# A change to a kernel

A Trainium2 kernel in Tile for eight cores. Each change is traced through the code before it is run; then its result is given, and at the end why.

## The inputs

From the reference program:

~~~python
D_MODEL = 1024
BATCH = 1
SEQ = 512
DEPTH = 1
HEAD_DIM = 64
D_PLE = 256
A_WIDTH = D_MODEL // 2
A_HEADS = A_WIDTH // HEAD_DIM
MOBA_BLOCK = 256
MOBA_TOPK = 3
Q_BLOCK = 128
REL_BUCKETS = 32
REL_MAX_DIST = 128
B_WIDTH = D_MODEL // 4
POOL_WINDOWS = (2, 4, 8, 16)
B_GROUPS = len(POOL_WINDOWS)
B_GROUP = B_WIDTH // B_GROUPS
C_WIDTH = D_MODEL // 4
C_HEADS = C_WIDTH // HEAD_DIM
SGU_CHUNK = 128
D_MIX = A_WIDTH + B_WIDTH + C_WIDTH
IN_WIDTHS = (A_WIDTH,) * 4 + (B_WIDTH,) * 2 + (C_WIDTH,) * 3
D_IN = sum(IN_WIDTHS)
EPS = 1e-6
NEG = -1e30
kernel_name = "hybrid_moba_pool_sgu_trunk"
_drawn_inputs = setup_float32
def setup_float32(seed: int = 0) -> dict:
    key = jax.random.key(0)
    ks = jax.random.split(key, 14)
    f32 = jnp.float32
    T = SGU_CHUNK
    return {
        'x': jax.random.normal(ks[0], (BATCH, SEQ, D_MODEL), f32),
        'p': jax.random.normal(ks[1], (DEPTH, BATCH, SEQ, D_PLE), f32),
        'norm_g': 1.0 + 0.1 * jax.random.normal(ks[2], (DEPTH, D_MODEL), f32),
        'w_in': jax.random.normal(ks[3], (DEPTH, D_MODEL, D_IN), f32) * D_MODEL ** -0.5,
        'w_out': jax.random.normal(ks[4], (DEPTH, D_MIX, D_MODEL), f32) * D_MIX ** -0.5,
        'rel_bias': 0.5 * jax.random.normal(ks[5], (REL_BUCKETS, A_HEADS), f32),
        'pool_w': jax.random.normal(ks[6], (DEPTH, B_GROUPS, B_GROUP, B_GROUP), f32) * B_GROUP ** -0.5,
        'pool_scale': 1.0 + 0.1 * jax.random.normal(ks[7], (DEPTH, B_WIDTH), f32),
        'sgu_w': jax.random.normal(ks[8], (DEPTH, C_HEADS, T, T), f32) * T ** -0.5,
        'sgu_b': 1.0 + 0.1 * jax.random.normal(ks[9], (DEPTH, C_HEADS, T), f32),
        'ple_w': jax.random.normal(ks[10], (DEPTH, D_PLE, D_MODEL), f32) * D_PLE ** -0.5,
        'ple_gate_w': jax.random.normal(ks[11], (DEPTH, D_MODEL, D_MODEL), f32) * D_MODEL ** -0.5,
        'final_g': 1.0 + 0.1 * jax.random.normal(ks[12], (D_MODEL,), f32),
    }
def setup_float32(seed=0):
    import zlib
    import numpy as np
    out = dict(_drawn_inputs(seed))
    spreads = {}
    factors = {}
    for name, (base, spread) in spreads.items():
        noise = np.random.default_rng([zlib.crc32(name.encode()), seed]).standard_normal(out[name].shape)
        drawn = base * np.exp(spread * noise) if base else spread * noise
        out[name] = __import__('jax').numpy.asarray(drawn.astype(out[name].dtype))
    for name, factor in factors.items():
        out[name] = (out[name] * factor).astype(out[name].dtype)
    return out
def setup_inputs():
    return {k: jnp.asarray(v).astype(jnp.bfloat16) for k, v in setup_float32(0).items()}
~~~

## The kernel

This version passes the check below.

~~~python
import math
import numpy as np
import concourse.bass as bass
from concourse import mybir
from concourse.libnrt import PhysicalAddress, get_dma_mask_from_physical, logical_to_physical_core_id
BF = mybir.dt.bfloat16
F32 = mybir.dt.float32
ACT = mybir.ActivationFunctionType
OP = mybir.AluOpType
AX = mybir.AxisListType
GROUPS = [list(range(8))]
CORES = ("core_a", "core_b", "hbm")
PAIRS = ("core_a", "core_b")
NEG = -1.0e30
EPS = 1e-6
WINDOWS = (2, 4, 8, 16)
def input_shard_spec():
    return {
        "x": (None, PAIRS, None),
        "norm_g": (None, "hbm"),
        "p": (None, None, PAIRS, None),
        "rel_bias": (None, CORES),
        "w_out": (None, None, "hbm"),
        "ple_w": (None, None, "hbm"),
        "ple_gate_w": (None, None, "hbm"),
        "final_g": ("hbm",),
        "pool_scale": (None, CORES),
        "pool_w": (None, PAIRS, None, "hbm"),
        "sgu_w": (None, PAIRS, None, None),
        "sgu_b": (None, PAIRS, None),
    }
def _bf16(a):
    import ml_dtypes
    return np.ascontiguousarray(np.asarray(a, np.float32).astype(ml_dtypes.bfloat16))
def _bucket(n):
    n = np.asarray(n)
    nf = np.maximum(n, 1).astype(np.float32)
    large = 16 + (np.log(nf / np.float32(16)) / np.float32(math.log(8.0)) * np.float32(16)).astype(np.int32)
    return np.where(n < 16, n, np.minimum(large, 31))
def _constants():
    ident = np.eye(128, dtype=np.float32)
    oh = np.zeros((32, 256), np.float32)
    oh[_bucket(255 - np.arange(256)), np.arange(256)] += 1.0
    oh[31] -= 1.0
    band = np.zeros((4, 128, 384), np.float32)
    s, t = np.arange(128)[:, None], np.arange(128)[None, :]
    for i, w in enumerate(WINDOWS):
        inside = (t - s >= 0) & (t - s < w)
        band[i, :, 0:128] = inside / np.minimum(t + 1.0, w) - (s == t)
        band[i, :, 128:256] = inside / w - (s == t)
        band[i, :, 256:384] = (t + 128 - s < w) / w
    tril = (t >= s).astype(np.float32)
    return ident, oh, band, tril
def _route(arm, rank):
    me = int(arm) % 128
    phys = logical_to_physical_core_id(arm.logical - arm.logical % 8 + rank)
    mask = 0xFFFF if phys == me else get_dma_mask_from_physical(me, phys)
    return phys % 8, PhysicalAddress.from_phys(phys).rid, mask
def _count(mask):
    return bin(mask).count("1")
def _arrivals(arm, dst, senders=range(8)):
    base = arm.logical - arm.logical % 8
    to = logical_to_physical_core_id(base + dst)
    total = 0
    for r in senders:
        frm = logical_to_physical_core_id(base + r)
        total += 16 if frm == to else _count(get_dma_mask_from_physical(frm, to))
    return total
def kernel(tc, ins, outs):
    nc = tc.nc
    ident_np, oh_np, band_np, tril_np = _constants()
    cb_d = nc.inline_tensor(_bf16(np.concatenate([ident_np, tril_np, ident_np[::-1]], 1)), name="c_bf")
    oh_d = nc.inline_tensor(_bf16(oh_np), name="c_oh")
    band_d = nc.inline_tensor(_bf16(band_np.reshape(4 * 128, 384)), name="c_band")
    zero = np.zeros_like(ident_np)
    im_d = nc.inline_tensor(_bf16(np.stack([np.concatenate(m, 1) for m in ((ident_np, zero), (zero, ident_np))])), name="c_im")
    out = outs[0]
    w_in = ins["w_in"]
    E = mybir.EngineType
    from contextlib import ExitStack
    with ExitStack() as st:
        sb = st.enter_context(tc.sbuf_pool(name="sb", bufs=1))
        ps = st.enter_context(tc.psum_pool(name="ps", bufs=1))
        st.enter_context(tc.manual_schedule(engines={E.PE, E.Activation, E.DVE, E.SP, E.Pool}))
        def T(name, shape, dt=BF):
            return sb.tile(shape, dt, name=name)
        def bank(name, tag, shape, dt=F32):
            return ps.tile(shape, dt, name=name, tag=tag, bufs=1)
        cb = T("cb", [128, 384])
        ident, tril, flip = cb[:, 0:128], cb[:, 128:256], cb[:, 256:384]
        rows = T("rows", [4, 128])
        xo = T("xo", [128, 2, 512])
        im = T("im", [128, 2, 128])
        Wq = T("Wq", [128, 8, 128])
        Wt = T("Wt", [128, 8, 128])
        Wvc = T("Wvc", [128, 8, 32])
        Wx = T("Wx", [128, 8, 64])
        Wg = T("Wg", [128, 8, 128])
        relb = T("relb", [32, 1])
        oh = T("oh", [32, 256])
        band = T("band", [128, 384])
        wp = T("wp", [64, 32])
        psc = T("psc", [64, 32])
        ws = T("ws", [128, 128])
        bs = T("bs", [128, 128])
        po = T("po", [128, 256])
        wo = T("wo", [128, 8, 512])
        wg = T("wg", [128, 8, 512])
        wple = T("wple", [128, 2, 512])
        fgr = T("fgr", [1, 512])
        Bf = T("Bf", [128, 256])
        grow = T("grow", [1, 384])
        OB = T("OB", [128, 8, 512])
        SQ = T("SQ", [128, 8, 2], F32)
        wv4 = w_in[0, :, 0:2048].rearrange("(k p) (b c) -> p k b c", p=128, b=4)
        w32 = w_in[0, :, 2304:3328].rearrange("(k p) (b c) -> p k b c", p=128, b=4)
        wpl = w_in[0, :, 2048:2304].rearrange("(k p) c -> p k c", p=128)
        w_out = ins["w_out"][0]
        warm = T("warm", [128, 512])
        tab = T("tab", [1, 8])
        seed = T("seed", [1, 8])
        nc.vector.memset(seed[:], 0.0)
        nc.vector.memset(warm[:], 0.0)
        def keep_warm(n, tag):
            junk = bank(f"junk{tag}{n}", tag, [128, 512])
            for _ in range(n):
                nc.tensor.matmul(junk[:], lhsT=warm[:, 0:128], rhs=warm[:], start=True, stop=True)
        xof = xo[:].rearrange("p h c -> p (h c)")
        xcut = 704
        nc.sync.dma_start(out=xof[:, 0:xcut], in_=ins["x"][0, :, 0:xcut])
        nc.scalar.dma_start(out=xof[:, xcut:], in_=ins["x"][0, :, xcut:])
        pid = nc.sync.partition_id()
        hf = pid % 2
        nc.sync.dma_start(out=im[:], in_=im_d[bass.ds(hf, 1)].rearrange("a p (m c) -> (a p) m c", m=2))
        nc.scalar.activation(tab[:], seed[:], ACT.Sqrt)
        nc.scalar.dma_start(out=rows[:], in_=ins["norm_g"][0].rearrange("(k p) -> k p", p=128))
        nc.scalar.dma_start(out=cb[:], in_=cb_d[:, :])
        nc.sync.dma_start(out=Wx[:], in_=wpl[:, :, bass.ds((pid // 2) * 64, 64)])
        nc.sync.dma_start(out=Wvc[:], in_=w32[:, :, 2, bass.ds(pid * 32, 32)])
        nc.sync.dma_start(out=Wq[:, :, 0:64], in_=wv4[:, :, 0, bass.ds(pid * 64, 64)])
        nc.sync.dma_start(out=Wq[:, :, 64:128], in_=wv4[:, :, 1, bass.ds(pid * 64, 64)])
        nc.gpsimd.dma_start(out=relb[:], in_=ins["rel_bias"][:, :])
        nc.gpsimd.dma_start(out=oh[:], in_=oh_d[:, :])
        nc.gpsimd.memset(grow[:], NEG)
        mhalf = T("mhalf", [128, 8], F32)
        eps = T("eps", [128, 1], F32)
        ones_b = T("ones_b", [1, 128])
        ones_z = T("ones_z", [128, 128])
        AU = T("AU", [128, 4, 64])
        VM = T("VM", [128, 4, 192])
        vn = T("vn", [128, 4, 32])
        qT = T("qT", [128, 512])
        kT = T("kT", [128, 512])
        nc.vector.memset(OB[:], 0.0)
        nc.vector.memset(SQ[:], 0.0)
        keep_warm(6, "b7")
        sq = T("sq", [128, 1024])
        ss = T("ss", [128, 2], F32)
        nc.scalar.activation(sq[:, 0:xcut], xof[:, 0:xcut], ACT.Square, scale=1.0 / 32, accum_out=ss[:, 0:1])
        nc.vector.scalar_tensor_tensor(
            sq[:, xcut:], xof[:, xcut:], 1.0 / 1024, xof[:, xcut:], op0=OP.mult, op1=OP.mult, accum_out=ss[:, 1:2]
        )
        nc.vector.tensor_scalar(ss[:, 1:2], ss[:, 1:2], EPS, None, op0=OP.add)
        rt = T("rt", [128, 1], F32)
        nc.scalar.activation(rt[:], ss[:, 0:1], ACT.Sqrt, bias=ss[:, 1:2])
        gT = T("gT", [128, 4], F32)
        rr = T("rr", [128, 1], F32)
        nc.vector.reciprocal(rr[:], rt[:])
        pv9 = bank("pv9", "b3", [128, 4], BF)
        nc.tensor.transpose(pv9[:], rows[:], cb[0:4, 0:4])
        dg = T("dg", [128, 2, 128])
        nc.vector.tensor_scalar(dg[:], im[:], rr[:], None, op0=OP.mult)
        nc.scalar.activation(tab[:], warm[0:1, 0:8], ACT.Exp)
        nc.vector.tensor_copy(gT[:], pv9[:])
        xn = [T(f"xn{a}", [128, 2, 128]) for a in range(2)]
        xg = [T(f"xg{a}", [128, 8, 2, 128]) for a in range(2)]
        for a in range(2):
            pxo = bank(f"pxo{a}", f"b{a}", [128, 2, 128])
            for k in range(2):
                for h in range(2):
                    nc.tensor.matmul(
                        pxo[:, k, :], lhsT=xo[:, h, (2 * a + k) * 128 : (2 * a + k + 1) * 128], rhs=dg[:, h, :], start=(h == 0), stop=(h == 1)
                    )
            nc.vector.tensor_tensor(
                xn[a][:], pxo[:], gT[:, 2 * a : 2 * a + 2].unsqueeze(2).broadcast_to([128, 2, 128]), op=OP.mult
            )
        with tc.collective(replica_groups=GROUPS, shared_outs=[g[:] for g in xg], sems=2) as cc:
            for a in range(2):
                n = cc.remote_dma_broadcast_einops(
                    xg[a][:].rearrange("p r k t -> p r (k t)"),
                    xn[a][:].rearrange("p k t -> p (k t)"),
                    remote_sem=cc.sems[a],
                    repeat="R p f -> S p R f",
                )
            for a in range(2):
                cc.wait_inc(cc.sems[a], n, acquire=[xg[a][:]])
        nc.gpsimd.dma_start(out=wp[:], in_=ins["pool_w"][0, 0])
        nc.gpsimd.dma_start(out=psc[:], in_=ins["pool_scale"][0:1, :].broadcast_to([64, 32]))
        pg = bank("pg", "b2", [1, 256])
        nc.tensor.matmul(pg[:], lhsT=relb[:], rhs=oh[:], start=True, stop=True)
        nc.scalar.copy(grow[:, 0:256], pg[:])
        gd = nc.dram_tensor("gd", [1, 384], BF, kind="Internal")
        nc.sync.dma_start(out=gd[:, :], in_=grow[:])
        nc.gpsimd.tensor_copy(Wt[0:1, 0, 32:33], xn[1][0:1, 0, 0:1])
        base = gd[:, :]
        nc.sync.dma_start(out=Bf[:], in_=bass.AP(base.tensor, base.offset, [[1, 128], [1, 256]]))
        nc.sync.dma_start(out=Wt[:, :, 32:64], in_=w32[:, :, 1, bass.ds(pid * 32, 32)])
        nc.sync.dma_start(out=Wt[:, :, 64:128], in_=wv4[:, :, 2, bass.ds(pid * 64, 64)])
        nc.sync.dma_start(out=Wg[:, :, 0:64], in_=wv4[:, :, 3, bass.ds(pid * 64, 64)])
        nc.sync.dma_start(out=Wg[:, :, 64:96], in_=w32[:, :, 0, bass.ds(pid * 32, 32)])
        nc.sync.dma_start(out=Wg[:, :, 96:128], in_=w32[:, :, 3, bass.ds(pid * 32, 32)])
        nc.sync.dma_start(out=ws[:], in_=ins["sgu_w"][0, 0])
        nc.sync.dma_start(out=band[:], in_=band_d[bass.ds((pid // 2) * 128, 128), :])
        nc.gpsimd.memset(mhalf[:], -0.5)
        nc.gpsimd.memset(eps[:], EPS)
        nc.gpsimd.memset(ones_b[:], 1.0)
        nc.gpsimd.memset(ones_z[:], 0.0)
        nc.gpsimd.memset(ones_z[0:1, :], 1.0)
        nc.gpsimd.memset(bs[:], 0.0)
        nc.sync.dma_start(out=bs[0:1, :], in_=ins["sgu_b"][0])
        nc.gpsimd.memset(qT[64:128, :], 0.0)
        nc.gpsimd.memset(kT[64:128, :], 0.0)
        nc.gpsimd.memset(VM[:, :, 64:128], 0.0)
        wps = T("wps", [64, 32])
        nc.gpsimd.tensor_tensor(wps[:], wp[:], psc[:], op=OP.mult)
        pwx = bank("pwx", "b6", [64, 8, 128], BF)
        for k in range(8):
            nc.tensor.transpose(pwx[:, k, :], Wx[:, k, :], ident)
        WxT = T("WxT", [64, 8, 128])
        nc.scalar.copy(WxT[:], pwx[:])
        keep_warm(4, "b7")
        pwf = bank("pwf", "b5", [128, 8, 32])
        for k in range(8):
            nc.tensor.matmul(pwf[:, k, :], lhsT=WxT[:, k, :], rhs=wps[:], start=True, stop=True)
        nc.vector.tensor_copy(Wt[:, :, 0:32], pwf[:])
        order = (0, 1, 4, 5, 2, 3, 6, 7)
        def xk(k):
            return xg[k % 4 // 2][:].rearrange("p (i h) k t -> p h k i t", h=2)[:, k // 4, k % 2]
        def proj(p_, W, n):
            k = order[n]
            nc.tensor.matmul(p_[:], lhsT=W[:, k, :], rhs=xk(k)[:, :, :], start=(n == 0), stop=(n == 7))
        def proj_tok(p_, W, i):
            for n, k in enumerate(order):
                nc.tensor.matmul(p_[:, i, :], lhsT=xk(k)[:, i, :], rhs=W[:, k, :], start=(n == 0), stop=(n == 7))
        S = [bank(f"S{i}", f"b{i}", [128, 512]) for i in range(4)]
        pqk = [bank(f"pqk{a}", t, [128, 256]) for a, t in enumerate(("b4", "b7"))]
        def proj_qk(n):
            k = order[n]
            for a in range(2):
                nc.tensor.matmul(pqk[a][:], lhsT=Wq[:, k, :], rhs=xk(k)[:, 2 * a : 2 * a + 2, :], start=(n == 0), stop=(n == 7))
        pvc = bank("pvc", "b5", [128, 4, 32])
        def proj_vc(ns):
            for i in range(4):
                for n in ns:
                    k = order[n]
                    nc.tensor.matmul(pvc[:, i, :], lhsT=xk(k)[:, i, :], rhs=Wvc[:, k, :], start=(n == 0 and i == 0), stop=(n == 7 and i == 3))
        for n in range(4):
            proj_qk(n)
        proj_vc(range(4))
        for n in range(4, 8):
            proj_qk(n)
        proj_vc(range(4, 8))
        for i in (3, 2, 1, 0):
            a, w = max(i - 1, 0) * 128, (i + 1) * 128
            nc.tensor.matmul(S[i][:, a:w], lhsT=flip, rhs=Bf[:, 256 - (w - a) : 256], start=True, stop=False)
        ptok = bank("ptok", "b6", [128, 4, 128])
        nc.vector.tensor_scalar(qT[0:64, 256:512], pqk[1][0:64, :], 0.125, None, op0=OP.mult)
        nc.scalar.copy(kT[0:64, 0:256], pqk[0][64:128, :])
        nc.vector.tensor_copy(kT[0:64, 256:512], pqk[1][64:128, :])
        nc.scalar.mul(qT[0:64, 0:256], pqk[0][0:64, :], 0.125)
        bst = T("bst", [128, 4, 6], F32)
        for i in range(4):
            nc.vector.bn_stats(bst[:, i, :], pvc[:, i, :])
        BST = T("BST", [128, 8, 24], F32)
        with tc.collective(replica_groups=GROUPS, shared_outs=[BST[:]], sems=1) as cc:
            (sem,) = cc.sems
            n = cc.remote_dma_broadcast_einops(BST[:], bst[:].rearrange("p a b -> p (a b)"), remote_sem=sem, repeat="R p f -> S p R f")
            cc.wait_inc(sem, n, acquire=[BST[:]])
        nc.gpsimd.tensor_copy(wo[0:1, 0, 0:1], bst[0:1, 0, 0:1])
        nc.sync.dma_start(out=wo[0:64, :, :], in_=w_out[0:512, :].rearrange("(k p) n -> p k n", p=64))
        nc.sync.dma_start(out=wo[64:96, :, :], in_=w_out[512:768, :].rearrange("(k p) n -> p k n", p=32))
        nc.sync.dma_start(out=wo[96:128, :, :], in_=w_out[768:1024, :].rearrange("(k p) n -> p k n", p=32))
        nc.sync.dma_start(out=po[:], in_=ins["p"][0, 0])
        nc.sync.dma_start(out=wple[:], in_=ins["ple_w"][0].rearrange("(k p) n -> p k n", p=128))
        nc.sync.dma_start(out=fgr[:], in_=ins["final_g"][:].unsqueeze(0))
        wgv = ins["ple_gate_w"][0].rearrange("(s k p) n -> s p k n", s=2, p=128)
        nc.sync.dma_start(out=wg[:, 0:4, :], in_=wgv[bass.ds(hf, 1)].rearrange("s p k n -> (s p) k n"))
        vcs = T("vcs", [128, 4, 32])
        nc.scalar.copy(vcs[:], pvc[:])
        P, D, PT = [None] * 4, [None] * 4, [None] * 4
        rs = T("rs", [128, 4], F32)
        ri = T("ri", [128, 4], F32)
        nm = T("nm", [128, 4], F32)
        def scores(i):
            n = (i + 1) * 128
            a = max(i - 1, 0) * 128
            q = qT[:, i * 128 : (i + 1) * 128]
            nc.tensor.matmul(S[i][:, a:n], lhsT=q, rhs=kT[:, a:n], start=False, stop=True)
            if a:
                nc.tensor.matmul(S[i][:, 0:a], lhsT=q, rhs=kT[:, 0:a], start=True, stop=True)
        def normalize(i):
            nc.vector.reciprocal(ri[:, i : i + 1], rs[:, i : i + 1])
            D[i] = T(f"D{i}", [128, (i + 1) * 128])
            nc.vector.tensor_scalar(D[i][:], P[i][:], ri[:, i : i + 1], None, op0=OP.mult)
        def probs_t(i):
            n = (i + 1) * 128
            pt = bank(f"PTp{i}", f"b{i}", [128, 512], BF)
            for j in range(i + 1):
                nc.tensor.transpose(pt[:, j * 128 : (j + 1) * 128], D[i][:, j * 128 : (j + 1) * 128], ident)
            PT[i] = T(f"PT{i}", [128, n])
            (nc.scalar.copy if i in (3, 1) else nc.vector.tensor_copy)(PT[i][:], pt[:, 0:n])
        def mix(i):
            py[i] = bank(f"py{i}", f"b{i}", [128, 128])
            o = py[i][:]
            for j in range(i + 1):
                nc.tensor.matmul(o, lhsT=VM[:, j, 0:128], rhs=PT[i][:, j * 128 : (j + 1) * 128], start=(j == 0), stop=False)
            nc.tensor.matmul(o, lhsT=VM[:, i, 64:192], rhs=ident, start=False, stop=True)
        py = [None] * 4
        def reduce(i):
            nc.vector.reduce_max(nm[:, i : i + 1], S[i][:, 0 : (i + 1) * 128], axis=AX.X, negate=True)
        def expo(i):
            n = (i + 1) * 128
            P[i] = T(f"P{i}", [128, n])
            nc.scalar.activation(P[i][:], S[i][:, 0:n], ACT.Exp, bias=nm[:, i : i + 1], accum_out=rs[:, i : i + 1])
        for i in (3, 2, 1, 0):
            scores(i)
            reduce(i)
            expo(i)
        th = T("th", [128, 512])
        sg = T("sg", [128, 512])
        pgt = {}
        gtok = (slice(0, 128), slice(128, 512))
        def gates(a, ns):
            if a not in pgt:
                pgt[a] = bank(f"pgt{a}", ("b5", "b4")[a], [128, (128, 384)[a]])
            for n in ns:
                k = order[n]
                nc.tensor.matmul(
                    pgt[a][:], lhsT=Wg[:, k, :], rhs=xk(k)[:, 0:1] if a == 0 else xk(k)[:, 1:4], start=(n == 0), stop=(n == 7)
                )
        def silu_th(a):
            nc.scalar.activation(th[:, gtok[a]], pgt[a][:], ACT.Tanh, scale=0.5)
        def silu_mul(a):
            nc.vector.scalar_tensor_tensor(sg[:, gtok[a]], th[:, gtok[a]], 1.0, pgt[a][:], op0=OP.add, op1=OP.mult)
        for i in range(3):
            proj_tok(ptok, Wt, i)
        normalize(3)
        mv = T("mv", [128, 4, 2], F32)
        for i in range(4):
            nc.vector.bn_aggr(mv[:, i, :], BST[:, :, 6 * i : 6 * i + 6])
        normalize(2)
        vare = T("vare", [128, 4], F32)
        nc.vector.tensor_scalar(vare[:], mv[:, :, 1], EPS, None, op0=OP.add)
        rstd = T("rstd", [128, 4], F32)
        nc.gpsimd.tensor_tensor(rstd[:], vare[:], mhalf[:, 0:4], op=OP.pow)
        vd = T("vd", [128, 4, 32], F32)
        nc.gpsimd.tensor_tensor(vd[:], vcs[:], mv[:, :, 0:1].broadcast_to([128, 4, 32]), op=OP.subtract)
        nc.gpsimd.tensor_tensor(vn[:], vd[:], rstd[:].unsqueeze(2).broadcast_to([128, 4, 32]), op=OP.mult)
        normalize(1)
        normalize(0)
        gates(1, range(4))
        probs_t(3)
        gates(1, range(4, 8))
        silu_th(1)
        probs_t(2)
        silu_mul(1)
        proj_tok(ptok, Wt, 3)
        nc.scalar.copy(AU[:], ptok[:, :, 0:64])
        nc.scalar.copy(VM[:, :, 0:64], ptok[:, :, 64:128])
        pws = bank("pws", "b7", [128, 128], BF)
        nc.tensor.transpose(pws[:], ws[:], ident)
        wsT = T("wsT", [128, 128])
        nc.vector.tensor_tensor(wsT[:], pws[:], tril, op=OP.mult)
        probs_t(1)
        probs_t(0)
        gates(0, range(8))
        silu_th(0)
        pb = bank("pb", "b7", [128, 4, 32])
        nc.tensor.matmul(pb[:, 0], lhsT=band[:, 0:128], rhs=AU[:, 0, 0:32], start=True, stop=True)
        nc.tensor.matmul(pb[:, 1:4], lhsT=band[:, 128:256], rhs=AU[:, 1:4, 0:32], start=True, stop=False)
        nc.tensor.matmul(pb[:, 1:4], lhsT=band[:, 256:384], rhs=AU[:, 0:3, 0:32], start=False, stop=True)
        nc.scalar.copy(VM[:, :, 128:160], pb[:])
        pu = bank("pu", "b6", [128, 4, 32])
        nc.tensor.matmul(pu[:], lhsT=bs[:], rhs=ones_z[:], start=True, stop=False)
        nc.tensor.matmul(pu[:], lhsT=wsT[:], rhs=vn[:], start=False, stop=True)
        nc.vector.tensor_tensor(VM[:, :, 160:192], pu[:], AU[:, :, 32:64], op=OP.mult)
        silu_mul(0)
        yT = T("yT", [128, 4, 2, 128])
        for i in (3, 2, 1):
            mix(i)
            c = slice(i * 128, (i + 1) * 128)
            nc.vector.scalar_tensor_tensor(yT[:, i, 0], py[i][:], 0.5, sg[:, c], op0=OP.mult, op1=OP.mult)
            nc.scalar.copy(yT[:, i, 1], yT[:, i, 0])
        mix(0)
        nc.vector.scalar_tensor_tensor(
            yT[:, 0],
            py[0][:].unsqueeze(1).broadcast_to([128, 2, 128]),
            0.5,
            sg[:, 0:128].unsqueeze(1).broadcast_to([128, 2, 128]),
            op0=OP.mult,
            op1=OP.mult,
        )
        nc.vector.tensor_copy(wg[0:1, 4, 0:1], yT[0:1, 0, 0, 0:1])
        nc.sync.dma_start(out=wg[:, 4:8, :], in_=wgv[bass.ds(1 - hf, 1)].rearrange("s p k n -> (s p) k n"))
        pp = bank("pp", "b5", [128, 2, 128], BF)
        for k in range(2):
            nc.tensor.transpose(pp[:, k, :], po[:, k * 128 : (k + 1) * 128], ident)
        pT = T("pT", [128, 2, 128])
        nc.scalar.copy(pT[:], pp[:])
        Y = T("Y", [128, 8, 128])
        with tc.collective(replica_groups=GROUPS, shared_outs=[Y[:]], sems=1) as cc:
            (sem,) = cc.sems
            n = cc.remote_dma_broadcast_einops(
                Y[:], yT[:].rearrange("p a b f -> p (a b) f"), remote_sem=sem, rearrange="R p S f -> S p R f"
            )
            cc.wait_inc(sem, n, acquire=[Y[:]])
        halves = (slice(0, 256), slice(256, 512))
        ph = [bank(f"ph{a}", t, [128, 256]) for a, t in enumerate(("b2", "b3"))]
        for a, c in enumerate(halves):
            for h in range(2):
                nc.tensor.matmul(ph[a][:], lhsT=im[:, h, :], rhs=xo[:, h, c], start=(h == 0), stop=False)
        pple = bank("pple", "b6", [128, 512])
        for k in range(2):
            nc.tensor.matmul(pple[:], lhsT=pT[:, k, :], rhs=wple[:, k, :], start=(k == 0), stop=(k == 1))
        ple = T("ple", [128, 512])
        nc.scalar.mul(ple[:], pple[:], 0.5)
        pfg = bank("pfg", "b5", [128, 512])
        nc.tensor.matmul(pfg[:], lhsT=ones_b[:], rhs=fgr[:], start=True, stop=True)
        fg = T("fg", [128, 512])
        nc.scalar.copy(fg[:], pfg[:])
        hb = T("hb", [128, 512])
        hT = T("hT", [128, 4, 128])
        hO = T("hO", [128, 4, 128])
        hp = T("hp", [128, 512])
        for a, c in enumerate(halves):
            for k in range(8):
                nc.tensor.matmul(ph[a][:], lhsT=Y[:, k, :], rhs=wo[:, k, c], start=False, stop=(k == 7))
            nc.scalar.copy(hb[:, c], ph[a][:])
        for a, c in enumerate(halves):
            pht = bank(f"pht{a}", f"b{a}", [128, 2, 128], BF)
            for j in range(2):
                nc.tensor.transpose(pht[:, j, :], hb[:, (2 * a + j) * 128 : (2 * a + j + 1) * 128], ident)
            nc.vector.tensor_copy(hT[:, 2 * a : 2 * a + 2], pht[:])
        with tc.collective(replica_groups=GROUPS, shared_outs=[hO[:]], sems=2, alternate_barrier_sems=True) as cc:
            for arm in tc.SwitchCoreId([E.Pool], n=128):
                pnc, rid, mask = _route(arm, arm.logical % 8 ^ 1)
                for a in range(2):
                    c = slice(2 * a, 2 * a + 2)
                    cc.remote_dma(hO[:, c], hT[:, c], remote_sem=cc.sems[a], pid=pnc, routing_id=rid, dma_engine_mask=mask)
                for a in range(2):
                    cc.wait_inc(cc.sems[a], _count(mask), acquire=[hO[:, 2 * a : 2 * a + 2]])
        pgg = [bank(f"pgg{a}", t, [128, 256]) for a, t in enumerate(("b4", "b7"))]
        for k in range(4):
            for a, c in enumerate(halves):
                nc.tensor.matmul(pgg[a][:], lhsT=hT[:, k, :], rhs=wg[:, k, c], start=(k == 0), stop=False)
        for a, c in enumerate(halves):
            for k in range(4):
                nc.tensor.matmul(pgg[a][:], lhsT=hO[:, k, :], rhs=wg[:, 4 + k, c], start=False, stop=(k == 3))
        for a, c in enumerate(halves):
            nc.vector.tensor_tensor(hp[:, c], ph[a][:], ple[:, c], op=OP.add)
        tg = T("tg", [128, 512])
        t1 = T("t1", [128, 512])
        h2 = T("h2", [128, 512])
        hg = T("hg", [128, 512])
        sq2 = T("sq2", [128, 512])
        s2 = T("s2", [128, 2], F32)
        for a, c in enumerate(halves):
            nc.scalar.activation(tg[:, c], pgg[a][:], ACT.Tanh, scale=0.5)
            nc.vector.tensor_tensor(t1[:, c], tg[:, c], ple[:, c], op=OP.mult)
            if a:
                nc.vector.tensor_tensor(hg[:, 0:256], h2[:, 0:256], fg[:, 0:256], op=OP.mult)
            nc.vector.tensor_tensor(h2[:, c], t1[:, c], hp[:, c], op=OP.add)
        nc.scalar.activation(sq2[:, 0:256], h2[:, 0:256], ACT.Square, scale=1.0 / 32, accum_out=s2[:, 0:1])
        nc.scalar.activation(tab[0:1, 0:2], s2[0:1, 0:1].broadcast_to([1, 2]), ACT.Sqrt)
        nc.vector.scalar_tensor_tensor(
            sq2[:, 256:512], h2[:, 256:512], 1.0 / 1024, h2[:, 256:512], op0=OP.mult, op1=OP.mult, accum_out=s2[:, 1:2]
        )
        nc.vector.tensor_tensor(hg[:, 256:512], h2[:, 256:512], fg[:, 256:512], op=OP.mult)
        with tc.collective(replica_groups=GROUPS, shared_outs=[OB[:], SQ[:]], sems=4) as cc:
            semA, semS, semB, semC = cc.sems
            OBp = OB[:].rearrange("p (a b) f -> p a b f", b=2)
            for arm in tc.SwitchCoreId([E.Pool], n=128):
                me = arm.logical % 8
                pnc, rid, mask = _route(arm, 0)
                to = dict(pid=pnc, routing_id=rid, dma_engine_mask=mask)
                if me % 2 == 0:
                    cc.remote_dma(OB[:, me, 0:256], hg[:, 0:256], remote_sem=semA, **to)
                cc.remote_dma(SQ[:, me, :], s2[:], remote_sem=semS, **to)
                if me % 2:
                    cc.remote_dma(OB[:, me, 0:256], hg[:, 0:256], remote_sem=semC, **to)
                cc.remote_dma(OB[:, me, 256:512], hg[:, 256:512], remote_sem=semB, **to)
                if me == 0:
                    total = _arrivals(arm, 0)
                    cc.wait_inc(semS, total, acquire=[SQ[:]])
                    even, odd = (_arrivals(arm, 0, range(b, 8, 2)) for b in range(2))
                    cc.wait_inc(semA, even, acquire=[OBp[:, :, 0, 0:256]])
                    cc.wait_inc(semC, odd, acquire=[OBp[:, :, 1, 0:256]])
                    cc.wait_inc(semB, total, acquire=[OB[:, :, 256:512]])
                else:
                    cc.wait_entry_barrier(synchronizes=[])
        ms2 = T("ms2", [128, 4], F32)
        nc.vector.reduce_sum(ms2[:], SQ[:].rearrange("p (a b) c -> p a (b c)", b=2), axis=AX.X)
        rt2 = T("rt2", [128, 4], F32)
        nc.scalar.activation(rt2[:], ms2[:], ACT.Sqrt, bias=eps[:])
        rf = T("rf", [128, 4], F32)
        nc.vector.reciprocal(rf[:], rt2[:])
        FO = T("FO", [128, 4, 2, 512])
        OBv = OB[:].rearrange("p (a b) f -> p a b f", b=2)
        outv = out[0].rearrange("(a t) (b f) -> a t b f", a=4, b=2)
        for n, (c, b) in enumerate((c, b) for c in halves for b in range(2)):
                for a in range(4):
                    if a == 2:
                        nc.scalar.mul(FO[:, a, b, c], OBv[:, a, b, c], rf[:, a : a + 1])
                    else:
                        nc.vector.tensor_scalar(FO[:, a, b, c], OBv[:, a, b, c], rf[:, a : a + 1], None, op0=OP.mult)
                    if a == 3 or n == 0 and a == 1:
                        aa = slice(0 if n else a - 1, a + 1)
                        nc.sync.dma_start(out=outv[aa, :, b, c].rearrange("a t f -> t a f"), in_=FO[:, aa, b, c])
~~~

## The check

Each version is built for the chip and then run in the instruction-level simulator with its race detector on. The run must end, and the outputs must be finite and agree with the reference within bounds. A version can fail by a data race, a semaphore race, a deadlock, NaN or inf, wrong values, a read of memory that it has not written, or a refusal by the build. The simulator fills memory that was never written with NaN and refuses most reads of bytes that still belong to an earlier tile. Tile gives a tile its slot at its first write; tiles of one tag take their slots in the order in which the code first writes them, while other ready work may be reordered; a deadlock over slots is found when the kernel is built. The race detector takes semaphore waits and drains, with what follows from them, as order. Queue order serves between TensorE's matmuls and transposes, except in the row-tile case below; on another engine it does not order a compute instruction's write after an earlier compute instruction's read, whatever the distance. It also counts as data races, when nothing orders them, two engines on one PSUM bank and 32-partition quadrant, reads included; two matmuls from different row tiles of one tiling mode into one bank and quadrant; and two Pool instructions in which different Q7 cores both read or both write the same 16 partitions, the cores being counted from each operand's start partition. A wait on an engine's compute instruction covers its earlier compute instructions. Most reads of SBUF or PSUM bytes last written under another tensor's name are refused, padding included.

## Change 1, to the kernel above

~~~diff
--- before.py
+++ after.py
@@ -151,9 +151,27 @@
         vn = T("vn", [128, 4, 32])
         qT = T("qT", [128, 512])
         kT = T("kT", [128, 512])
+        nc.gpsimd.dma_start(out=wp[:], in_=ins["pool_w"][0, 0])
+        nc.gpsimd.dma_start(out=psc[:], in_=ins["pool_scale"][0:1, :].broadcast_to([64, 32]))
+        nc.gpsimd.memset(mhalf[:], -0.5)
+        nc.gpsimd.memset(eps[:], EPS)
+        nc.gpsimd.memset(ones_b[:], 1.0)
+        nc.gpsimd.memset(ones_z[:], 0.0)
+        nc.gpsimd.memset(ones_z[0:1, :], 1.0)
+        nc.gpsimd.memset(bs[:], 0.0)
+        nc.sync.dma_start(out=bs[0:1, :], in_=ins["sgu_b"][0])
+        nc.gpsimd.memset(qT[64:128, :], 0.0)
+        nc.gpsimd.memset(kT[64:128, :], 0.0)
+        nc.gpsimd.memset(VM[:, :, 64:128], 0.0)
+        wps = T("wps", [64, 32])
+        nc.gpsimd.tensor_tensor(wps[:], wp[:], psc[:], op=OP.mult)
         nc.vector.memset(OB[:], 0.0)
         nc.vector.memset(SQ[:], 0.0)
         keep_warm(6, "b7")
+        pg = bank("pg", "b2", [1, 256])
+        nc.tensor.matmul(pg[:], lhsT=relb[:], rhs=oh[:], start=True, stop=True)
+        nc.gpsimd.tensor_copy(grow[:, 0:256], pg[:])
+        gd = nc.dram_tensor("gd", [1, 384], BF, kind="Internal")
         sq = T("sq", [128, 1024])
         ss = T("ss", [128, 2], F32)
         nc.scalar.activation(sq[:, 0:xcut], xof[:, 0:xcut], ACT.Square, scale=1.0 / 32, accum_out=ss[:, 0:1])
@@ -166,8 +184,10 @@
         gT = T("gT", [128, 4], F32)
         rr = T("rr", [128, 1], F32)
         nc.vector.reciprocal(rr[:], rt[:])
+        keep_warm(2, "b7")
         pv9 = bank("pv9", "b3", [128, 4], BF)
         nc.tensor.transpose(pv9[:], rows[:], cb[0:4, 0:4])
+        nc.sync.dma_start(out=gd[:, :], in_=grow[:])
         dg = T("dg", [128, 2, 128])
         nc.vector.tensor_scalar(dg[:], im[:], rr[:], None, op0=OP.mult)
         nc.scalar.activation(tab[:], warm[0:1, 0:8], ACT.Exp)
@@ -194,13 +214,6 @@
                 )
             for a in range(2):
                 cc.wait_inc(cc.sems[a], n, acquire=[xg[a][:]])
-        nc.gpsimd.dma_start(out=wp[:], in_=ins["pool_w"][0, 0])
-        nc.gpsimd.dma_start(out=psc[:], in_=ins["pool_scale"][0:1, :].broadcast_to([64, 32]))
-        pg = bank("pg", "b2", [1, 256])
-        nc.tensor.matmul(pg[:], lhsT=relb[:], rhs=oh[:], start=True, stop=True)
-        nc.scalar.copy(grow[:, 0:256], pg[:])
-        gd = nc.dram_tensor("gd", [1, 384], BF, kind="Internal")
-        nc.sync.dma_start(out=gd[:, :], in_=grow[:])
         nc.gpsimd.tensor_copy(Wt[0:1, 0, 32:33], xn[1][0:1, 0, 0:1])
         base = gd[:, :]
         nc.sync.dma_start(out=Bf[:], in_=bass.AP(base.tensor, base.offset, [[1, 128], [1, 256]]))
@@ -211,18 +224,6 @@
         nc.sync.dma_start(out=Wg[:, :, 96:128], in_=w32[:, :, 3, bass.ds(pid * 32, 32)])
         nc.sync.dma_start(out=ws[:], in_=ins["sgu_w"][0, 0])
         nc.sync.dma_start(out=band[:], in_=band_d[bass.ds((pid // 2) * 128, 128), :])
-        nc.gpsimd.memset(mhalf[:], -0.5)
-        nc.gpsimd.memset(eps[:], EPS)
-        nc.gpsimd.memset(ones_b[:], 1.0)
-        nc.gpsimd.memset(ones_z[:], 0.0)
-        nc.gpsimd.memset(ones_z[0:1, :], 1.0)
-        nc.gpsimd.memset(bs[:], 0.0)
-        nc.sync.dma_start(out=bs[0:1, :], in_=ins["sgu_b"][0])
-        nc.gpsimd.memset(qT[64:128, :], 0.0)
-        nc.gpsimd.memset(kT[64:128, :], 0.0)
-        nc.gpsimd.memset(VM[:, :, 64:128], 0.0)
-        wps = T("wps", [64, 32])
-        nc.gpsimd.tensor_tensor(wps[:], wp[:], psc[:], op=OP.mult)
         pwx = bank("pwx", "b6", [64, 8, 128], BF)
         for k in range(8):
             nc.tensor.transpose(pwx[:, k, :], Wx[:, k, :], ident)
~~~

### Trace

1. Hunks in order.
 - Hunk 1, after `kT = T(...)`: the `wp` and `psc` loads, the Pool memsets of `mhalf`, `eps`, `ones_b`, `ones_z`, `bs`, `qT`, `kT`, `VM`, the SP load of `bs[0:1]` and the Pool multiply into `wps` now come before the first collective. After `keep_warm(6, "b7")` come `pg` (tag b2, [1, 256] F32, PSUM), its matmul, the evacuation `nc.gpsimd.tensor_copy(grow[:, 0:256], pg[:])`, and `gd`.
 - Hunk 2: `keep_warm(2, "b7")` is added, and the store of `grow` to `gd` moves to after the `pv9` transpose.
 - Hunks 3 and 4: the old positions are removed. The evacuation there was `nc.scalar.copy(grow[:, 0:256], pg[:])`.

2. Moved Pool memsets. `mhalf`, `eps`, `ones_b`, `ones_z`, `VM`, `qT` and `kT` are all declared just above the new place, so the names exist. `ones_z` is zeroed over 128 partitions, then row 0 is set to 1.0. Both writes of row 0 fall to Q7 core 0, since both operands start at partition 0. `qT[64:128, :]` starts at partition 64, its cores are counted from there, and it follows the same memsets as before the change. The consumers (`pu`, `scores`, `mix`, the `pow`, `pfg`, `rt2`) all stay later. Nothing opens here.

3. `bs`: is the SP load into `bs[0:1, :]` ordered after `nc.gpsimd.memset(bs[:], 0.0)`? It is a write after write on one tile across a Pool instruction and a DMA. Tile tracks it and emits the wait, and the textual order memset then DMA is kept. Closed by that pair of lines.

4. `wps`: `nc.gpsimd.tensor_tensor(wps[:], wp[:], psc[:], op=OP.mult)` reads two SBUF tiles, both written by DMAs a few lines above it. `wp` and `psc` are [64, 32], `wps` matches. The DMA completions gate it. Pool then stalls on those loads before reaching the collective; that costs time and makes no cycle, since neither load depends on the collective.

5. `pg` tag b2 order. First writes on b2 are now `pg`, then `S2`, `PTp2`, `py2`, `ph0`. `pxo` uses b0 and b1, so b2 has no earlier holder. A [1, 256] F32 output is 1024 bytes, inside one 2 KiB bank. The operands `relb` [32, 1] and `oh` [32, 256] are loaded by Pool DMAs above. The matmul is sound.

6. `keep_warm(2, "b7")`: the name becomes `junkb72`, against `junkb76` and `junkb74`, so no clash. Order on b7 is junk6, junk2, junk4, `pqk1`; junk is never read, TensorE writes only, and a slot passes on after the last write. No cycle appears.

7. The evacuation. Is `nc.gpsimd.tensor_copy(grow[:, 0:256], pg[:])` legal for its engine? `pg` comes from `bank(...)`, which allocates from `ps`, opened as `tc.psum_pool(name="ps", bufs=1)`. So the source is PSUM. The engine is named outright as `nc.gpsimd`, not `nc.any`, so nothing reroutes it to VectorE or ScalarE. The Trainium skill's PSUM page gives GpSimd neither read nor write of PSUM, and states that any GpSimd op with a PSUM operand fails the back end's BIR verifier. No other line copies `pg` to SBUF first. The passing code sent this evacuation through ScalarE, which may read PSUM; every other Pool compute instruction in the kernel has SBUF operands: the memsets, `wps` from `wp` and `psc`, `rstd` from `vare`, `vd` from `vcs` and `mv`, `vn` from `vd` and `rstd`, `Wt` from `xn[1]`, `wo` from `bst`. The suspicion stands: this operand is refused before anything runs.

8. Remaining places. `grow` is first filled with NEG by a Pool memset of row 0, then overwritten in 0:256 by Pool on the same partition; both belong to core 0 and Tile orders the overlap. The store `nc.sync.dma_start(out=gd[:, :], in_=grow[:])` follows both in text. `Bf` reads `gd` through a hand-built `bass.AP` with steps [1, 128] and [1, 256]: last index 127 + 255 = 382, inside 384. It is still written after the `gd` store, and the store is now earlier, so this read stays behind it as before.

9. SP queue: the `gd` store now waits on `grow`, ahead of the post-collective loads. Its producers (the NEG memset and the copy on Pool, and behind the copy `relb`, `oh` and the matmul) need no later SP instruction. `keep_warm(6)` before the matmul reads `warm`, set by VectorE. No cycle. SBUF growth is nil, since only positions moved.

10. Weighing. Moves, tags, names and orders all hold. One fault remains, certain on every schedule and met at build: a Pool instruction with a PSUM source. The forecast is a refusal of the kernel by the build, with no run taking place.

Verdict before the run: the build refuses it (chance of passing: 3 in 100).

### Result

The version was refused by the build.

~~~text
ValueError: I-181 (InstTensorCopy): ins[0], tensor 'pg_179', is in PSUM, which the Pool engine (nc.gpsimd) cannot read or write, and the compiler refuses it. Issue this instruction on nc.vector or nc.scalar, or give it a tensor in SBUF
~~~

## Trying a fix

Step 7 found this fault. In the message, I-181 (InstTensorCopy) is the evacuation into `grow[:, 0:256]`, and `ins[0]`, `pg_179`, is its source `pg`. A repair needs an engine that reads PSUM; `nc.scalar`, which the passing kernel used, keeps the new place.

~~~diff
--- before.py
+++ after.py
@@ -171,5 +171,5 @@
         pg = bank("pg", "b2", [1, 256])
         nc.tensor.matmul(pg[:], lhsT=relb[:], rhs=oh[:], start=True, stop=True)
-        nc.gpsimd.tensor_copy(grow[:, 0:256], pg[:])
+        nc.scalar.copy(grow[:, 0:256], pg[:])
         gd = nc.dram_tensor("gd", [1, 384], BF, kind="Internal")
         sq = T("sq", [128, 1024])
~~~

ScalarE may read PSUM, and the other Pool compute instructions have SBUF operands. The copy now sits ahead of the first `ACT.Square` and waits for `relb`, `oh`, the matmul and the NEG memset of `grow`, none of which needs later ScalarE work. `S2` takes bank b2 after this read. The main remaining risk is a race that the refusal hid among the moved lines; the tracked tile and `gd` accesses make that small. Chance of passing: 92 in 100.

The patched version passed the check.

The run confirms that the build accepts the ScalarE copy and that the check passes; the patched version was not run on a chip. The patch cures the fault: the evacuation now has an engine that reads PSUM. It adds no wait beyond the copy's own dependencies, behind which the later ScalarE work queues, and gives up only the change's move of this copy to Pool. The hoisted lines passed together, so no run proves any of them alone.

## Why change 1 failed

GpSimd can neither read nor write PSUM. The rule stands on the Trainium skill's PSUM page, whatever the order of events, so the early place of the copy plays no part. Before the change the same matmul filled `pg`, and `nc.scalar.copy(grow[:, 0:256], pg[:])` emptied it on an engine that may read PSUM. That choice of engine was the protection.

On a chip. The build refuses this version, so no program exists and nothing reaches a chip.

The trace in hindsight. Step 7 decided the case, and it holds. Recounts agree: `pg` takes 256 × 4 = 1024 bytes, and the last `Bf` index is 127 + 255 = 382, below 384. The refusal left the closings in steps 2 to 6, 8 and 9 untested. The patched version keeps the hoisted memsets, the early `bs[0:1, :]` load, the `wps` product, the `pg` matmul, `keep_warm(2, "b7")` and the early `gd` store, and its pass supports those closings in the simulator. It does not test the Pool write of `grow` in step 8, which it gives to ScalarE, and in step 9 the `gd` store now waits on ScalarE too. The trace named no second fault, and none showed.

To carry over. When a change moves an instruction to another engine, look up the memory pool of every operand: a tile from a PSUM pool cannot be read or written by `nc.gpsimd`, so its evacuation must stay on VectorE or ScalarE.
